# A change to a kernel

A Trainium2 kernel in raw Bass. Each change is traced through the code before it is run; then its result is given, and at the end why.

## The inputs

From the reference program:

~~~python
D_MODEL = 1024
BATCH = 1
SEQ = 256
DEPTH = 1
HEAD_DIM = 64
ROT_DIM = HEAD_DIM // 4
ROPE_THETA = 500000.0
NORM_EPS = 1e-6
NEG_INF = -1e30
BIG = 1e30
A_HEADS = 8
A_BLOCK = 256
A_TOPK = 3
A_QBLOCK = 64
B_HEADS = 8
B_KV_HEADS = 2
B_GROUP = B_HEADS // B_KV_HEADS
CMP_LEN = 32
CMP_STRIDE = 16
CMP_HIDDEN = 256
SLC_BLOCK = 64
SLC_TOPN = 16
WINDOW = 512
B_QBLOCK = 64
PEER_HEADS = 8
PEER_NKEYS = 128
PEER_N = PEER_NKEYS * PEER_NKEYS
PEER_QDIM = 256
PEER_HALF = PEER_QDIM // 2
PEER_TOPK = 16
PEER_CHUNK = 128
A_WIDTH = A_HEADS * HEAD_DIM
B_WIDTH = B_HEADS * HEAD_DIM
B_KV_WIDTH = B_KV_HEADS * HEAD_DIM
N_BRANCH = 2
IN_COLS = 3 * A_WIDTH + B_WIDTH + 6 * B_KV_WIDTH + 3 * B_HEADS + N_BRANCH * D_MODEL
DEPTH_2 = 2
CHUNK = 64
MEM_LEN = 256
SGU_BLOCK = 128
A_GROUPS = 4
A_WIDTH_2 = D_MODEL // 2
A_GROUP_DIM = A_WIDTH_2 // A_GROUPS
POOL_WINDOWS = (2, 4, 8, 16)
B_WIDTH_2 = D_MODEL // 2
B_GROUP_DIM = B_WIDTH_2 // len(POOL_WINDOWS)
C_WIDTH = D_MODEL
CONV_K = 3
def setup_inputs(seed=0):
    out = dict(first_inputs(seed))
    for name, value in second_inputs(seed + 1).items():
        if name != "x":
            out[name + "_2"] = value
    return out
def setup_inputs(seed=0):
    import zlib
    import numpy as np
    out = dict(_drawn_inputs(seed))
    spreads = {}
    factors = {'b_merge': 3.157,
     'a_q_g': 4.745,
     'a_k_g': 4.021,
     'b_q_g': 4.045,
     'b_kc_g': 6.275,
     'b_ks_g': 5.648,
     'b_kw_g': 5.597,
     'cmp_pos_k': 4.902,
     'cmp_k_b1': 8.0,
     'cmp_k_b2': 8.0,
     'cmp_v_b1': 5.91,
     'cmp_v_b2': 3.634,
     'sgu_ln_g_2': 7.22,
     'sgu_ln_b_2': 25.642,
     'sgu_b_2': 3.167,
     'ffn_conv_b_2': 8.0,
     'pool_scale_2': 3.466}
    for name, (base, spread) in spreads.items():
        noise = np.random.default_rng([zlib.crc32(name.encode()), seed]).standard_normal(out[name].shape)
        drawn = base * np.exp(spread * noise) if base else spread * noise
        out[name] = __import__('jax').numpy.asarray(drawn.astype(out[name].dtype))
    for name, factor in factors.items():
        out[name] = (out[name] * factor).astype(out[name].dtype)
    return out
~~~

## The kernel

This version passes the check below. Parts that the changes do not touch are left out, as marked.

~~~python
from contextlib import ExitStack
import numpy as np
import concourse.bass as bass
from concourse import mybir
F32 = mybir.dt.float32
F16 = mybir.dt.float16
U32 = mybir.dt.uint32
ALU = mybir.AluOpType
ACT = mybir.ActivationFunctionType
AXX = mybir.AxisListType.X
P = 128
D = 1024
KT = D // P
T = 256
TT = T // P
NEG = -1e30
NORM_EPS = 1e-6
LN_EPS = 1e-5
ALPHA = 4.0 ** 0.25
SLOT = 2048
RING = 4
HEAD = 64
ROT = 16
QSCALE = HEAD ** -0.5
PAIRS = 4
QK_COLS = 28 * HEAD
V_A = QK_COLS
V_B = V_A + 512
PROJ = V_B + 256
NCMP, CMP_LEN, CMP_STRIDE = 15, 32, 16
CJ = CMP_LEN // 2
# ... lines 32 to 48 stand in the diff
def v_fetch(m):
    return m + U_FIRST if m < PAIRS_HALF else m + CHUNKS
TOPK = 16
PH = 8
GSCALE = 4096.0
FT = 22
FT_TAIL = 4
FT_PAIRS = FT // 2 - FT_TAIL
def up_slot(j):
    split = 2 * FT_PAIRS + 2
    return j if j < 2 else 2 + 3 * ((j - 2) // 2) + j % 2 if j < split else 2 + 3 * FT_PAIRS + j - split
def up_bank(j):
    return j if j < 4 else j % 2 if j < 2 * FT_PAIRS + 2 else j % 4
def hid_place(j):
    return j % 4 if j < 2 * FT_PAIRS else 4 + j - 2 * FT_PAIRS
def turn_banks(n, i):
    if n < 2:
        return ((0, 1), (2, 3))[i] if n == 0 else ((4, 5), (0, 1))[i]
    return (0, 1) if i == 0 else (3, 5) if n == 5 else (4, 5)
XH = 4
XSCALE = 256.0 ** -0.5
SECTIONS = [("k0", 4), ("proj", 10), ("bc", 2), ("mgate_a", 4), ("cmp", 4), ("mgate_b", 4),
# ... lines 71 to 81 left out
for _name, _n in [("ident", P), ("causal", 2 * P), ("cmp_mask", TT * HEAD), ("any_cmp", TT),
# ... lines 83 to 85 left out
                  ("ffn_conv", 2 * FT * 4), ("c_conv", KT * 3), ("fold", HEAD), ("fold_b", SPARSE_B)]:
# ... lines 87 to 90 left out
N_FIRST = 704
# ... lines 92 to 111 left out
def build(nc, streams, small_d, first_d, second_d, mem_d, x_d, u_rows, v_rows, kv_scratch, out_d):
    ctx = ExitStack()
    with ctx:
# ... lines 115 to 118 left out
        ring = sb("ring", [P, RING, SLOT])
        xres = sb("xres", [P, TT, D])
        xT = sb("xT", [P, KT, T])
# ... lines 122 to 127 left out
        sel16 = sb("sel16", [P, 4, DENSE], F16)
# ... lines 129 to 131 left out
        zeros = sb("zeros", [P, P])
        pairs = sb("sparse_pairs", [P, 2, CHUNKS])
        dots = sb("sparse_dots", [P, 2, CHUNKS])
        H_WORDS = EXPERT_BLOCKS * DENSE
        ARENA = H_WORDS + (ROWS + 4) * D + KT * T + KT * T
        arena = sb("arena", [P, ARENA])
# ... lines 138 to 141 left out
        ident = sm("ident")
        class Area:
            at = 0
            def take(self, n):
                a, self.at = self.at, self.at + n
                assert self.at <= ARENA, self.at
                return arena[:, a:a + n]
        a1 = Area()
        first = a1.take(N_FIRST)
        w_bgate = first[:, 0:192].rearrange("p (k n) -> p k n", k=KT)
        keys = first[:, 192:448].rearrange("p (s n) -> p s n", s=2)
        cmp_w2 = first[:, 448:704].rearrange("p (k m n) -> p k m n", k=2, m=2)
# ... lines 154 to 183 left out
        v_stage = kv_stage[:, KT * T:].rearrange("p (i n) -> p i n", i=TT)
        assert a_kv.at <= mark_hid
        a2 = Area()
        a2.at = N_FIRST
        pqT = a2.take(16 * T).rearrange("p (j t) -> p j t", j=16)
        assert a2.at <= mark - TT * D
        a2.at = HALF_BLOCKS * DENSE
        sc = a2.take(TT * 16 * P).rearrange("p (i j n) -> p i j n", i=TT, j=16)
        cand = a2.take(8 * 256).rearrange("p (h n) -> p h n", h=PH)
        pick16 = cand.rearrange("p h n -> p (h n)").bitcast(F16)[:, 0:TOPK * TOPK * PH]\
            .rearrange("p (k a h) -> p k a h", k=TOPK, a=TOPK)
        top_v = a2.take(16 * TOPK).rearrange("p (j k) -> p j k", j=16)
        top_i = a2.take(16 * TOPK).rearrange("p (j k) -> p j k", j=16)
        top16 = a2.take(PH * TOPK).bitcast(F16).rearrange("p (s a h) -> p s a h", s=2, a=TOPK)
        val = a2.take(PH * TOPK).rearrange("p (h k) -> p h k", h=PH)
        pos_u = a2.take(PH * TOPK).rearrange("p (h k) -> p h k", h=PH)
        digit_u = a2.take(PH * TOPK).rearrange("p (h k) -> p h k", h=PH)
        digit16 = a2.take(PH * TOPK // 2).bitcast(F16).rearrange("p (k h) -> p k h", k=TOPK)
        gate = a2.take(PH * TOPK).rearrange("p (h k) -> p h k", h=PH)
        gate_r = a2.take(2 * PH).rearrange("p (s h) -> p s h", s=2)
# ... lines 204 to 217 stand in the diff
        second = a4.take(N_SECOND)
        def s2(name):
            a, n = SECOND[name]
            return second[:, a:a + n]
        sgu_w = s2("sgu_w").rearrange("p (g n) -> p g n", g=4)
        pool_w = s2("pool_w").rearrange("p (g n) -> p g n", g=4)
        sgu_ln = s2("sgu_ln").rearrange("p (s n) -> p s n", s=2)
        inv_count = s2("inv_count").rearrange("p (g t) -> p g t", g=4)
        ln_p = s2("ln").rearrange("p (l s n) -> p l s n", l=6, s=2)
        y2T = a4.take(8 * T).rearrange("p (j t) -> p j t", j=8)
        kv_all = a4.take(4 * KT * T)
        mark2 = a4.at
        u_sb = a4.take(TT * 512).rearrange("p (i n) -> p i n", i=TT)
        v_sb = a4.take(TT * 512).rearrange("p (i n) -> p i n", i=TT)
        PADT = 16 + T
        pool_a = a4.take(4 * PADT).rearrange("p (g t) -> p g t", g=4)
        pool_b = a4.take(4 * PADT).rearrange("p (g t) -> p g t", g=4)
        pool_c = a4.take(4 * PADT).rearrange("p (g t) -> p g t", g=4)
        a5 = Area()
        a5.at = mark2
# ... lines 238 to 279 left out
        x_wide_ready = sem("x_wide_ready")
# ... lines 281 to 286 left out
        pairs_staged, pairs_in = sem("pairs_staged"), sem("pairs_in")
        row_in = [sem(f"row_in_{b}") for b in range(ROWS)]
# ... lines 289 to 325 left out
        def _(pe):
# ... lines 327 to 348 left out
            def turn_tile(n, i):
# ... lines 350 to 354 left out
                for hf, bank in enumerate(turn_banks(n, i)):
                    for k in range(4):
                        c = (4 * hf + k) * P
                        ins = pe.transpose(ps[:, bank, k * P:(k + 1) * P], source[:, i, c:c + P], ident)
# ... lines 359 to 380 left out
            def tiles_in(n, weights, banks, between=None, after=None):
                held = []
                for i in range(TT):
# ... lines 384 to 388 left out
                    for s, bank in enumerate(banks):
# ... lines 390 to 395 left out
                        for t in range(2):
                            for k in range(KT):
                                ins = pe.matmul(ps[:, bank, t * T + i * P:t * T + (i + 1) * P],
                                                held[s][:, k * 2 * P + t * P:k * 2 * P + (t + 1) * P],
                                                xT[:, k, i * P:(i + 1) * P], start=(k == 0), stop=(k == KT - 1))
# ... lines 401 to 417 left out
            for c in range(5):
# ... lines 419 to 422 left out
                for kh in range(2):
                    w = slot("proj", 2 * c + kh)
                    token_major(w, 4 + 2 * (c % 2), xT, 4 * kh, 4, kh == 0, kh == 1)\
                        .then_inc(slot_done, 1)
            pe.wait_ge(first_in, 16)
            for i in range(TT):
                for k in range(KT):
                    ins = pe.matmul(ps[:, 0, 24 * i:24 * (i + 1)], xT[:, k, i * P:(i + 1) * P],
                                    w_bgate[:, k, :], start=(k == 0), stop=(k == KT - 1))
            ins.then_inc(bgate_psum, 1)
            for s in range(2):
                w = slot("bc", s)
                feature_major(w, 1 + s, xT).then_inc(slot_done, 1)
            for s in range(4):
# ... lines 437 to 441 left out
                feature_major(w, 3 if s % 2 == 0 else 0, xT).then_inc(slot_done, 1)
            pe.wait_ge(qkv_copied, 10)
            for u in range(7):
# ... lines 445 to 447 left out
                for j in range(2):
                    for i in range(TT):
                        c = (2 * u + j) * P
                        ins = pe.transpose(ps[:, 4 + u % 4, (2 * j + i) * P:(2 * j + i + 1) * P],
                                           qkv[:, i, c:c + P], ident)
# ... lines 453 to 494 left out
            def turn_probs(u):
# ... lines 496 to 500 left out
                for br in range(2 if kind == "moba" else 4):
                    for kt in range(i + 1):
                        ins = pe.transpose(ps[:, 4 + k // 4, (k % 4) * P:(k % 4 + 1) * P],
                                           prob[:, u % 2, br, kt * P:(kt + 1) * P], ident)
                        k += 1
                if kind == "nsa":
                    ins = pe.transpose(ps[:, 2 * (u % 2), 0:P], prob_c[:, u % 2, :], ident)
# ... lines 508 to 534 left out
            def fill(n):
# ... lines 536 to 539 left out
                if n < 4:
                    w = slot("mgate_b", n)
                    feature_major(w, 6, xT).then_inc(slot_done, 1)
# ... lines 543 to 561 left out
            for u in range(NU + 2):
                if u < NU:
# ... lines 564 to 569 left out
                    if u == 6:
                        pe.wait_ge(kc_ready, 1)
                        pe.transpose(ps[:, 5, P:2 * P], kc2, ident).then_inc(kcT_psum, 1)
# ... lines 573 to 590 left out
                if i == 0:
                    pe.wait_ge(merged_ready, 2 * s + 4 if s < 2 else 2 * s + 2)
            tiles_out(lambda s: slot("w_out", s), lambda k, i: mT[:, k, i * P:(i + 1) * P], 1, ready=merged, bank0=0)
            def key_scores(h):
                pe.wait_ge(pq_ready, h + 1)
                if h >= 2:
                    pe.wait_ge(keys_copied, h - 1)
                for i in range(TT):
                    for s in range(2):
                        ins = pe.matmul(ps[:, 6 + h % 2, (2 * i + s) * P:(2 * i + s + 1) * P],
                                        pqT[:, 2 * h + s, i * P:(i + 1) * P], keys[:, s, :],
                                        start=True, stop=True)
                ins.then_inc(keys_psum, 1)
            QUERY_BANKS = (4, 5, 2, 3, 4, 5, 4, 5)
            tiles_in(1, lambda s: slot("peer_q", s), QUERY_BANKS[0:4], after=key_scores)
            def sparse_rows():
                pe.wait_ge(pq_ready, 4)
                for k in range(KT):
                    for r in range(2):
                        pe.matmul(ps[HEAD * r:HEAD * (r + 1), k // 4, (k % 4) * P:(k % 4 + 1) * P],
                                  xT[:, k, T - SPARSE_A:T], ident, start=True, stop=True)
# ... lines 612 to 618 stand in the diff
                pe.wait_ge(pq_ready, h - 3 if h < 6 else h - 1)
                w = slot("peer_q", h)
                feature_major(w, QUERY_BANKS[h], xT).then_inc(slot_done, 1)
                key_scores(h - 1)
            pe.wait_ge(x_sparse_ready, 1)
            pe.wait_ge(x_ready, 2)
            for q in range(4):
                for k in (2 * q, 2 * q + 1):
                    for i in range(TT):
                        c = (k % 2) * T + i * P
                        ins = pe.transpose(ps[:, q, c:c + P], xres[:, i, k * P:(k + 1) * P], ident)
                ins.then_inc(xres_T_psum, 1)
            key_scores(PH - 1)
            pe.wait_ge(xres_T_ready, 2)
            base_u, base_v = START["peer_u"], START["peer_v"]
            def place_wait(place, turns):
                pe.wait_ge(loaded[place % RING], 16 * (place // RING + 1) + turns * 16)
                return ring[:, place % RING, :]
            def up_block(w, o, n, first=False):
                if not first:
                    pe.wait_ge(expert_gelu, n - 1)
                for k in range(KT):
                    ins = pe.matmul(ps[:, o % 2, 0:DENSE], w[:, (o % 2) * D + k * P:(o % 2) * D + (k + 1) * P],
                                    xT[:, k, 0:DENSE], start=(k == 0), stop=(k == KT - 1))
                ins.then_inc(slot_done if o % 2 else expert_psum, 1)
            def down_block(w, o, n, last=False):
                for k in range(KT):
                    c = (k % 2) * T
                    ins = pe.matmul(ps[:, 4 + k // 2, c:c + DENSE],
# ... lines 648 to 651 left out
            def gates(q, b, hf, first=False):
                pe.wait_ge(e_ready, q + 1)
                if not first:
                    pe.wait_ge(gates_applied, q - 1)
                for t in range(GROUP):
                    for part in range(2):
                        ins = pe.matmul(ps[:, 2 + b, t * HEAD:(t + 1) * HEAD], e2[:, b, t, :],
                                        e1[:, b, part, t, :], start=(part == 0), stop=(part == 1))
                ins.then_inc(gates_psum, 1)
            def up_turn(m, blocks, n0, turns, first=False):
                for o in range(blocks):
                    if o % 2 == 0:
                        w = place_wait(base_u + (n0 + o) // 2, turns)
                    up_block(w, o, m * blocks + n0 + o, first and o < 2)
            up_turn(0, 8, 0, 0, first=True)
            with pe.Fori(1, HALF_BLOCKS // 8 - 1) as m:
                up_turn(m, 8, 0, m)
            pe.wait_ge(xres_T_ready, 4)
            for n, i in enumerate(TILES):
                pe.wait_ge(routed_ready, n + 1)
                for j in range(4):
                    ins = pe.transpose(ps[:, 2 + n, j * P:(j + 1) * P], routed[:, i, j, :], ident)
                ins.then_inc(routed_psum, 1)
            up_turn(HALF_BLOCKS // 8 - 1, 8, 0, HALF_BLOCKS // 8 - 1)
            pe.wait_ge(sel_ready, 2)
            def mixed(hf):
                g = 0
                for o in range(HALF_BLOCKS):
                    place = (base_u, base_v)[hf] + (HALF_BLOCKS * (1 - hf) + o) // 2
                    if o % 2 == 0:
                        w = place_wait(place, 0)
                    if hf == 0:
                        up_block(w, o, HALF_BLOCKS + o)
# ... lines 685 to 691 stand in the diff
            pe.wait_ge(xres_T_ready, 4)
            pe.wait_ge(zeros_ready, 1)
            pe.wait_ge(gates_applied, GROUPS)
            for b in range(4):
                pe.matmul(ps[:, 4 + b, :], zeros[:], zeros[:].unsqueeze(1).to_broadcast([P, 4, P]),
                          start=True, stop=False, skip_group_check=True)
            mixed(1)
            def down_turn(m, turns, last=False):
                for o in range(8):
                    if o % 2 == 0:
                        w = place_wait(base_v + (HALF_BLOCKS + o) // 2, turns)
                    down_block(w, o, m * 8 + HALF_BLOCKS + o, last=False)
            pe.wait_ge(gates_applied, 2 * GROUPS)
            with pe.Fori(0, 7) as m:
                down_turn(m, m)
            down_turn(7, 7, last=True)
            pe.wait_ge(row_added, CHUNKS)
            for k in range(KT):
                for part, (name, n) in enumerate((("fold", SPARSE_A), ("fold_b", SPARSE_B))):
                    c = (k % 2) * T + (T - SPARSE_A, DENSE)[part]
                    pe.matmul(ps[:, 4 + k // 2, c:c + n], sparse_sum[:, part, k * P:(k + 1) * P], sm(name),
                              start=False, stop=True, skip_group_check=True)
            pe.transpose(ps[:, 0, 0:P], zeros[:], ident).then_inc(peer_psum, 1)
            pos[0] += EXPERT_BLOCKS
            pe.wait_ge(x2_ready, 4)
            for s in range(2):
                w = slot("ab_pool", s)
                feature_major(w, s, xT).then_inc(slot_done, 1)
            def ab_half(c):
                for kh in range(2):
                    w = slot("ab_vu", 2 * c + kh)
                    token_major(w, 4 + 2 * c, xT, 4 * kh, 4, kh == 0, kh == 1).then_inc(slot_done, 1)
            ab_half(0)
            pe.wait_ge(xb_copied, 2)
            for i in range(TT):
                for hf in range(2):
                    for k in range(4):
                        ins = pe.transpose(ps[:, 2 * i + hf, k * P:(k + 1) * P],
                                           xT[:, 4 * hf + k, i * P:(i + 1) * P], ident)
# ... lines 731 to 747 left out
            for i in range(TT):
                pe.wait_ge(ya_ready, i + 1)
                for g in range(4):
                    ins = pe.transpose(ps[:, 2 + i, g * P:(g + 1) * P], u_sb[:, i, g * P:(g + 1) * P], ident)
# ... lines 752 to 755 left out
            def cross(layer):
# ... lines 757 to 766 left out
                def xturn(i):
                    for b in range(2):
                        pe.wait_ge(xprob_ready, 4 * layer + 2 * i + b + 1)
                        for n in range(4):
                            ins = pe.transpose(ps[:, (4, 2)[i] + b, n * P:(n + 1) * P],
                                               xprob[:, 2 * b + n // 2, (n % 2) * P:(n % 2 + 1) * P], ident)
# ... lines 773 to 800 left out
            def feed_forward(layer):
                d0 = FT * layer
                name = f"ffn{layer}"
                def up(j, bank, free):
                    w = slot(name, up_slot(j))
                    pe.wait_ge(ffn_hid, free)
                    feature_major(w, bank, xT).then_inc(slot_done, 1)
# ... lines 808 to 836 left out
            for n in range(4, 12):
# ... lines 838 to 841 left out
                feature_major(w, 4 * (m % 2) + n % 3, xT).then_inc(slot_done, 1)
# ... lines 843 to 847 left out
        def _(act):
# ... lines 849 to 852 left out
            act.dma_start(first, first_d).then_inc(first_in, 16)
# ... lines 854 to 974 left out
                act.wait_ge(xres_T_psum, q + 1)
                act.copy(xres_T[:, 2 * q:2 * q + 2, :].rearrange("p k t -> p (k t)"), ps[:, q, :])\
                    .then_inc(xres_T_ready, 1)
            keys_copy(PH - 1)
            def expert_act(n, b, m):
                if b == 0:
                    act.wait_ge(expert_psum, m + 1)
                else:
                    act.wait_ge(slot_done, m + (START["peer_u"] + 1))
                act.activation(H[:, n, :], ps[:, b, 0:DENSE], ACT.Gelu_apprx_tanh).then_inc(expert_gelu, 1)
            g = gate.rearrange("p h k -> p (h k)")
            at = 0
            for i, stop in enumerate((2, 26)):
                with act.Fori(at, stop) as n:
                    for b in range(2):
                        expert_act(n * 2 + b, b, n)
                at = stop
                act.wait_ge(gate_shift, i + 1)
                act.activation(g, g, ACT.Exp).then_inc(gate_exp, 1)
            with act.Fori(at, HALF_BLOCKS // 2) as n:
# ... lines 995 to 1001 stand in the diff
            for c, dots_wanted, done in ((slice(0, PAIRS_HALF), PAIRS_HALF, dot_gelu),
                                         (slice(PAIRS_HALF, CHUNKS), CHUNKS, dot_gelu_b)):
                act.wait_ge(dot_ready, dots_wanted)
                act.activation(dots[:, 1, c], dots[:, 0, c], ACT.Gelu_apprx_tanh).then_inc(done, 1)
            def turned(n, i):
                act.wait_ge(xt_psum, 4 * n + 2 * i + 1)
                act.copy(xT[:, 0:4, i * P:(i + 1) * P],
                         ps[:, turn_banks(n, i)[0], :].rearrange("p (k t) -> p k t", k=4)).then_inc(xT_by_act, 1)
            act.wait_ge(arena_free, 1)
            for q in range(2):
                act.wait_ge(slot_done, START["ab_pool"] + q + 1)
                act.copy(pool_a[:, 2 * q:2 * q + 2, 16:PADT],
                         ps[:, q, :].rearrange("p (g t) -> p g t", g=2)).then_inc(xb_copied, 1)
            def ab_half(c):
                act.wait_ge(slot_done, START["ab_vu"] + 2 * c + 2)
                for i in range(TT):
                    ins = act.activation((v_sb, u_sb)[c][:, i, :], ps[:, 4 + 2 * c + i, :], ACT.Gelu_apprx_tanh)
                ins.then_inc(act_step, 1)
            ab_half(0)
            for q in range(4):
# ... lines 1022 to 1111 left out
        def _(dve):
            step = Count(dve, dve_step)
            link = step.link
            def rms_rows(n):
                g0 = SMALL["norm_g"][0] + KT * n
                for i in range(TT):
# ... lines 1118 to 1124 left out
                    for hf in range(2):
                        dve.wait_ge(xt_psum, 4 * n + 2 * i + hf + 1)
                        g = small[:, g0 + 4 * hf:g0 + 4 * hf + 4].unsqueeze(2).to_broadcast([P, 4, P])
                        dve.tensor_tensor(xT[:, 4 * hf:4 * hf + 4, i * P:(i + 1) * P],
# ... lines 1129 to 1131 left out
            dve.tensor_copy(iota_ah[:], sm("iota")[:, 0:TOPK].unsqueeze(2).to_broadcast([P, TOPK, PH]))
            dve.tensor_copy(iota16[:], sm("iota")).then_inc(iota_ready, 1)
            dve.memset(zeros[:], 0.0).then_inc(zeros_ready, 1)
# ... lines 1135 to 1137 left out
            def head_norm(grp):
# ... lines 1139 to 1151 left out
                for i in range(TT):
                    v = qkv[:, i, c0:c0 + w].rearrange("p (h d) -> p h d", h=nh)
                    rs = stat[:, 24 + i * nh:24 + (i + 1) * nh].unsqueeze(2).to_broadcast([P, nh, HEAD])
# ... lines 1155 to 1157 left out
                for i in range(TT):
                    if grp < 3:
                        v = qkv[:, i, c0:c0 + w].rearrange("p (h d) -> p h d", h=nh)
                        g = small[:, ga:ga + HEAD].unsqueeze(1).to_broadcast([P, nh, HEAD])
                    else:
                        v = qkv[:, i, c0:c0 + w].rearrange("p (s h d) -> p s h d", s=2, h=2)
                        g = small[:, ga:ga + 2 * HEAD].rearrange("p (s d) -> p s d", s=2)\
                            .unsqueeze(2).to_broadcast([P, 2, 2, HEAD])
# ... lines 1166 to 1169 left out
                for i in range(TT):
                    v = qkv[:, i, c0:c0 + w].rearrange("p (h d) -> p h d", h=nh)
                    for o in range(2):
                        s = small[:, sa + ROT * i + 8 * o:sa + ROT * i + 8 * o + 8]\
                            .unsqueeze(1).to_broadcast([P, nh, 8])
# ... lines 1175 to 1177 left out
                for i in range(TT):
                    v = qkv[:, i, c0:c0 + w].rearrange("p (h d) -> p h d", h=nh)
                    c = small[:, ca + ROT * i:ca + ROT * (i + 1)].unsqueeze(1).to_broadcast([P, nh, ROT])
# ... lines 1181 to 1188 left out
            for kv in range(2):
# ... lines 1190 to 1194 left out
                for g in range(2):
                    v = XT[:, 2 * kv + g, :].rearrange("p (n j z) -> p j n z", j=8, z=2)
                    for a in range(2):
                        pe_ = small[:, pa + 8 * a:pa + 8 * a + 8].unsqueeze(2).to_broadcast([P, 8, NCMP])
# ... lines 1199 to 1284 left out
            dve.wait_ge(kv_spilled, 16)
            for q in range(2):
                dve.wait_ge(slot_done, START["merge"] + 2 * q + 2)
                for j in range(4):
                    n = 4 * q + j
                    tmp = merge_tmp.rearrange("p (b t) -> p b t", b=2)
                    g = gT.rearrange("p (b j) t -> p b j t", b=2)[:, :, n, :]
                    link(dve.tensor_tensor(tmp, ps[:, 4 * q + j, :].rearrange("p (b t) -> p b t", b=2),
                                           g, ALU.mult))
                    link(dve.tensor_tensor(mT[:, n, :], tmp[:, 0, :], tmp[:, 1, :], ALU.add))
                    dve.memset(mark_cell[:], 0.0).then_inc(merged_ready, 1)
            def add_out(i):
                if i == 0:
                    dve.wait_ge(tile_psum, 1)
                else:
                    dve.wait_ge(slot_done, START["w_out"] + 4)
                for hf in range(2):
                    v = xres[:, i, 512 * hf:512 * (hf + 1)]
                    ins = dve.tensor_tensor(v, v, ps[:, 2 * i + hf, :], ALU.add)
                link(ins)
                dve.memset(mark_cell[:], 0.0).then_inc(x_ready, 1)
# ... lines 1306 to 1313 stand in the diff
            def best16(rows, src, vals, idx, between=0):
                for j in rows:
                    ins = dve.max(vals[:, j, 0:8], src[:, j, :])
                link(ins)
                row_dots(between)
                for j in rows:
                    ins = dve.max_index(idx[:, j, 0:8], vals[:, j, 0:8], src[:, j, :])
                link(ins)
                row_dots(between)
                for j in rows:
                    ins = dve.match_replace(src[:, j, :], vals[:, j, 0:8], src[:, j, :], -3e38)
                link(ins)
                row_dots(between)
                for j in rows:
                    ins = dve.max(vals[:, j, 8:16], src[:, j, :])
                link(ins)
                row_dots(between)
                for j in rows:
                    ins = dve.max_index(idx[:, j, 8:16], vals[:, j, 8:16], src[:, j, :])
                link(ins)
                row_dots(between)
            dots_done = [0]
            def row_dots(count):
                for m in range(dots_done[0], dots_done[0] + count):
                    f = u_fetch(m)
                    b = f % ROWS
                    dve.wait_ge(row_in[b], 16 * (f // ROWS + 1))
                    dve.tensor_tensor_reduce(fetched[:, b, :], fetched[:, b, :], x_sparse[:, m // PAIRS_HALF, :], 1.0, 0.0, ALU.mult, ALU.add,
# ... lines 1342 to 1345 left out
            def candidates(heads):
                tv = top_v.rearrange("p (h s) k -> p h s k", s=2)
                c4 = cand.rearrange("p h (a b) -> p h a b", a=TOPK)
                for h in heads:
                    ins = dve.tensor_tensor(c4[:, h], tv[:, h, 0, :].unsqueeze(2).to_broadcast([P, TOPK, TOPK]),
                                            tv[:, h, 1, :].unsqueeze(1).to_broadcast([P, TOPK, TOPK]), ALU.add)
                link(ins)
            def pick(i, h0, nh, between=0):
                hs = slice(h0, h0 + nh)
                wide = [P, TOPK, TOPK, nh]
                for n in range(2):
                    ins = dve.tensor_copy(top16[:, n, :, hs], ti.rearrange("p (h s) k -> p s k h", s=2)[:, n, :, hs])
                link(ins)
                pk, d16 = pick16[:, :, :, hs], digit16[:, :, hs]
                for n in range(2):
                    if n == 0:
                        link(dve.tensor_single_scalar(du[:, hs], pu[:, hs], 4, ALU.logical_shift_right))
                    else:
                        link(dve.tensor_single_scalar(du[:, hs], pu[:, hs], 15, ALU.bitwise_and))
                    link(dve.tensor_copy(d16, du[:, hs].rearrange("p h k -> p k h")))
                    row_dots(between)
                    link(dve.tensor_tensor(pk, d16.unsqueeze(2).to_broadcast(wide),
                                           iota_ah[:, :, hs].unsqueeze(1).to_broadcast(wide), ALU.is_equal))
                    link(dve.tensor_tensor(pk, pk, top16[:, n, :, hs].unsqueeze(1).to_broadcast(wide), ALU.mult))
                    for w in (8, 4, 2):
                        link(dve.tensor_tensor(pk[:, :, 0:w], pk[:, :, 0:w], pk[:, :, w:2 * w], ALU.add))
                    link(dve.tensor_tensor(routed[:, i, n, :].rearrange("p (h k) -> p k h", h=PH)[:, :, hs],
                                           pk[:, :, 0], pk[:, :, 1], ALU.add))
# ... lines 1374 to 1379 stand in the diff
                candidates([h])
                best16([h], cand, val, pu)
                if h == PH - 1:
                    shift_gates()
                if h % 4 == 3:
                    pick(1, h - 3, 4)
            dve.wait_ge(x_sparse_ready, 1)
            for turn_no, i in enumerate(TILES):
                if turn_no:
                    best16(range(16), sc[:, i], top_v, ti, 2)
                    candidates(range(PH))
                    best16(range(PH), cand, val, pu, 2)
                    shift_gates()
                    pick(i, 0, PH, 2)
                    row_dots(DOTS_ROUTING - dots_done[0])
                dve.wait_ge(gate_exp, turn_no + 1)
                link(dve.tensor_reduce(gate_r[:, 0, :], gate, AXX, ALU.add))
                link(dve.reciprocal(gate_r[:, 1, :], gate_r[:, 0, :]))
                link(dve.tensor_tensor(gate, gate, gate_r[:, 1, :].unsqueeze(2).to_broadcast([P, PH, TOPK]),
                                       ALU.mult))
                gf = gate.rearrange("p h k -> p (h k)")
                if i == 1:
                    up_rows, b_rows = slice(P - SPARSE_A, P), slice(P // 4, P // 2)
                    for dst, rows, h0, n in ((pairs, up_rows, 0, PAIRS_HALF),
                                             (pairs_out, up_rows, PAIRS_HALF, PAIRS_HALF),
                                             (pairs_out_b, b_rows, 0, P)):
# ... lines 1406 to 1418 left out
            def row_adds(count):
                for m in range(adds_done[0], adds_done[0] + count):
                    f, part = v_fetch(m), m // PAIRS_HALF
                    b = f % ROWS
                    dve.wait_ge(row_in[b], 16 * (f // ROWS + 1))
                    total = sparse_sum[:, part, :]
                    if m % PAIRS_HALF == 0:
# ... lines 1426 to 1433 left out
            for n, i in enumerate(TILES):
                dve.wait_ge(routed_psum, n + 1)
                w = min(P, DENSE - i * P)
# ... lines 1437 to 1440 left out
            def one_hots(g, q, b, hf, first=False):
                if not first:
                    dve.wait_ge(gates_psum, q - 1)
                def key(j, n):
                    return sel16[:, j, g * GROUP:(g + 1) * GROUP].unsqueeze(2).to_broadcast([P, GROUP, n])
                def numbers(a, n):
                    return iota16[:, a:a + n].unsqueeze(1).to_broadcast([P, GROUP, n])
                dve.tensor_tensor(e2[:, b], numbers(0, P), key(1, P), ALU.is_equal)
                link(dve.tensor_tensor(e_same[:, b], numbers(hf * HEAD, HEAD), key(0, HEAD), ALU.is_equal))
                gates_of = sel16[:, 2:4, g * GROUP:(g + 1) * GROUP].unsqueeze(3).to_broadcast([P, 2, GROUP, HEAD])
                dve.tensor_tensor(e1[:, b], e_same[:, b].unsqueeze(1).to_broadcast([P, 2, GROUP, HEAD]), gates_of,
                                  ALU.mult).then_inc(e_ready, 1)
            def apply_gates(g, q, b, hf):
                dve.wait_ge(gates_psum, q + 1)
                h = H[:, hf * HALF_BLOCKS:(hf + 1) * HALF_BLOCKS, g * GROUP:(g + 1) * GROUP]
                dve.scalar_tensor_tensor(h, h, 1.0 / GSCALE, ps[:, 2 + b, :].rearrange("p (t n) -> p n t", t=GROUP),
                                         ALU.mult, ALU.mult).then_inc(gates_applied, 1)
            def weigh(c, gelu, ready):
                dve.wait_ge(gelu, 1)
                dve.tensor_tensor(dots[:, 0, c], dots[:, 1, c], pairs[:, 1, c], ALU.mult).then_inc(ready, 1)
                dve.wait_ge(ready, 1)
# ... lines 1462 to 1479 stand in the diff
            row_adds(CHUNKS - adds_done[0])
            dve.wait_ge(peer_psum, 1)
            dve.memset(mark_cell[:], 0.0).then_inc(arena_free, 1)
            for q in range(4):
                dve.tensor_tensor(xT[:, 2 * q:2 * q + 2, :].rearrange("p k t -> p (k t)"),
                                  ps[:, 4 + q, :], xres_T[:, 2 * q:2 * q + 2, :].rearrange("p k t -> p (k t)"),
                                  ALU.add).then_inc(x2_ready, 1)
            def turned(n, i):
                dve.wait_ge(xt_psum, 4 * n + 2 * i + 2)
                dve.tensor_copy(xT[:, 4:8, i * P:(i + 1) * P],
                                ps[:, turn_banks(n, i)[1], :].rearrange("p (k t) -> p k t", k=4))\
                    .then_inc(xT_by_dve, 1)
            dve.wait_ge(second_early_in, 16)
            dve.memset(sgu_w[HEAD:P, :, 0:HEAD], 0.0)
            for a in (pool_a, pool_b, pool_c):
                ins = dve.memset(a[:, :, 0:16], 0.0)
            ins.then_inc(pads_zero, 1)
            dve.wait_ge(pads_zero, 1)
            dve.wait_ge(xb_copied, 2)
            link(dve.tensor_tensor(pool_b[:, :, 16:PADT], pool_a[:, :, 16:PADT], pool_a[:, :, 15:PADT - 1], ALU.add))
# ... lines 1500 to 1562 left out
            def cross(layer):
# ... lines 1564 to 1569 left out
                def xscale(i, b):
# ... lines 1571 to 1574 left out
                    dve.tensor_tensor(v, v, inv.unsqueeze(2).to_broadcast([P, 2, T]), ALU.mult)\
# ... lines 1576 to 1648 left out
        def _(pool):
# ... lines 1650 to 1673 left out
            pool.wait_ge(kc_square, 1)
            inv_root(stat[:, 41:42], stat[:, 40:41], 1, 1.0 / HEAD, NORM_EPS).then_inc(kc_rstd, 1)
            for n in range(1, 4):
                spill(n, kv_stage[:, HALF_KV * (n % 2):HALF_KV * (n % 2 + 1)])
            row_inverse(1)
            pool.wait_ge(pairs_staged, 3)
            pool.dma_start(pairs[0:SPARSE_A, :, 0:PAIRS_HALF], pairs_out[SPARSE_A:P]).then_inc(pairs_in, 16)
            pool.wait_ge(pairs_in, 16)
            pool.wait_ge(kv_spilled, 64)
            def fetch(table, m, b):
                pool.indirect_dma_start(
                    fetched[:, b, :], None, table,
                    bass.IndirectOffsetOnAxis(ap=pairs[:, 0, m:m + 1].bitcast(U32), axis=0),
                    bounds_check=EXPERT_BLOCKS * P - 1, oob_is_err=True).then_inc(row_in[b], 16)
            b_first = T - SPARSE - P
            def fetch_u(m):
                fetch(u_rows, m, u_fetch(m) % ROWS)
            def fetch_v(m):
                fetch(v_rows, m, v_fetch(m) % ROWS)
            for m in range(U_FIRST):
# ... lines 1694 to 1705 stand in the diff
                    pool.wait_ge(dot_ready, U_FIRST - ROWS + 1 + m)
                else:
                    pool.wait_ge(row_added, m - ROWS + 1)
                fetch_v(m)
            for m in range(U_FIRST, CHUNKS):
                if m < U_FIRST + ROWS:
                    pool.wait_ge(row_added, PAIRS_HALF - ROWS + 1 + m - U_FIRST)
                else:
                    pool.wait_ge(dot_ready, m - ROWS + 1)
                fetch_u(m)
            for m in range(PAIRS_HALF, CHUNKS):
                if m < PAIRS_HALF + ROWS:
                    pool.wait_ge(dot_ready, CHUNKS - ROWS + 1 + m - PAIRS_HALF)
                else:
                    pool.wait_ge(row_added, m - ROWS + 1)
                fetch_v(m)
            pool.wait_ge(arena_free, 1)
            pool.wait_ge(kv_spilled, 64)
            def load_ln(n):
                a = N_SECOND_EARLY + 2 * D * n
# ... lines 1726 to 1759 left out
def _stream(a):
# ... lines 1761 to 1767 left out
    proj = np.concatenate([cols["aq"], cols["ak"], bq, cols["bks"], cols["bkw"], cols["av"],
                           cols["bvs"], cols["bvw"]], 1)
    bc = np.concatenate([cols["bkc"].reshape(D, 2, HEAD), cols["bvc"].reshape(D, 2, HEAD)], 1)
# ... lines 1771 to 1796 left out
        up = a["ffn_w_up_2"][layer].reshape(D, 2, FT, P).transpose(0, 2, 1, 3).reshape(D, 2 * FT * P)
        up, down = _slots_feature(up), _slots_rows(a["ffn_w_down_2"][layer])
        order = [up[0:2]]
# ... lines 1800 to 1803 left out
    stream = np.concatenate(parts, 0)
    assert stream.shape == (SLOTS, P, SLOT), stream.shape
    return stream
def _small(a):
    out = np.zeros((P, N_SMALL), np.float32)
    def put(name, v):
        at, n = SMALL[name]
        out[:, at:at + n] = np.asarray(v).reshape(-1, n)
    row = np.arange(P)[:, None]
    tok = np.arange(TT)[None, :] * P + row
    put("ident", np.eye(P))
    put("causal", np.concatenate([np.zeros((P, P)), np.where(np.arange(P)[None, :] <= row, 0.0, NEG)], 1))
    n = np.arange(HEAD)[None, None, :]
    seen = (n < NCMP) & (CMP_STRIDE * n + CMP_LEN - 1 <= tok[:, :, None])
    put("cmp_mask", np.where(seen, 0.0, NEG).reshape(P, -1))
    put("any_cmp", (tok >= CMP_LEN - 1).astype(np.float32))
    inv = np.float32(500000.0) ** (-np.arange(0, ROT, 2, dtype=np.float32) / np.float32(ROT))
    ang = tok.astype(np.float32)[:, :, None] * inv
    c, s = np.cos(ang), np.sin(ang)
    put("rope_c", np.concatenate([c, c], 2).reshape(P, -1))
    put("rope_s", np.concatenate([-s, s], 2).reshape(P, -1))
    put("iota", np.arange(P)[None, :])
    put("norm_g", np.concatenate([a["norm1_g"][0].reshape(KT, P).T, a["norm2_g"][0].reshape(KT, P).T], 1))
    put("qk_g", np.concatenate([a[k][0] for k in ("a_q_g", "a_k_g", "b_q_g", "b_ks_g", "b_kw_g")])[None])
    put("kc_g", a["b_kc_g"])
    put("b_merge", a["b_merge"][0].reshape(16, P).T)
    put("pos", np.concatenate([a[k][0].reshape(CJ, P).T for k in ("cmp_pos_k", "cmp_pos_v")], 1))
    put("cmp_b1", np.concatenate([a[k][0].reshape(2, P).T for k in ("cmp_k_b1", "cmp_v_b1")], 1))
    put("cmp_b2", np.concatenate([a["cmp_k_b2"][0], a["cmp_v_b2"][0]])[None])
# ... lines 1833 to 1839 stand in the diff
    return out
def _first(a):
    bg = a["w_in"][0][:, 2816:2840].reshape(KT, P, 2, 4, 3)
    return np.ascontiguousarray(np.concatenate([
        bg.transpose(1, 0, 4, 3, 2).reshape(P, -1),
        a["peer_k1"][0].T, a["peer_k2"][0].T,
        a["cmp_k_w2"][0].reshape(2, P, HEAD).transpose(1, 0, 2).reshape(P, -1),
        a["cmp_v_w2"][0].reshape(2, P, HEAD).transpose(1, 0, 2).reshape(P, -1)], 1))
def _second(a):
    tok = np.arange(T) + 1
    inv = np.stack([np.float32(1) / np.minimum(tok, w).astype(np.float32) for w in (2, 4, 8, 16)])
    names = ["ln_mix", "ln_xa", "ln_ffn"]
    ln = np.concatenate([np.concatenate([a[f"{n}_g_2"][l], a[f"{n}_b_2"][l]]) for l in range(2) for n in names])
    return np.ascontiguousarray(np.concatenate([
        a["sgu_w_2"][0].transpose(2, 0, 1).reshape(P, -1),
        a["pool_w_2"][0].transpose(1, 0, 2).reshape(P, -1),
        np.broadcast_to(np.concatenate([a["sgu_ln_g_2"][0], a["sgu_ln_b_2"][0]])[None], (P, 1024)),
        np.broadcast_to(inv.reshape(1, -1), (P, 4 * T)),
        np.broadcast_to(ln[None], (P, ln.size))], 1))
def kernel(**inputs):
    import concourse.bacc as bacc
# ... lines 1861 to 1878 left out
~~~

## The check

Each version is built for the chip and then run in the instruction-level simulator with its race detector on. The run must end, and the outputs must be finite and agree with the reference within bounds. A version can fail by a data race, a semaphore race, a deadlock, NaN or inf, wrong values, a read of memory that it has not written, or a refusal by the build. The simulator fills memory that was never written with NaN and refuses most reads of bytes that still belong to an earlier tile.

## Change 1, to the kernel above

~~~diff
--- before.py
+++ after.py
@@ -32,17 +32,18 @@
 EXPERT_BLOCKS = 128
 HALF_BLOCKS = EXPERT_BLOCKS // 2
 SPARSE_A = 64
-SPARSE_B = 32
+SPARSE_B = 24
+SETS_B = P // SPARSE_B
 SPARSE = SPARSE_A + SPARSE_B
 DENSE = T - SPARSE
 GROUP = 8
 GROUPS = DENSE // GROUP
 PAIRS_HALF = 64
-PAIRS_QUARTER = 32
-CHUNKS = PAIRS_HALF + PAIRS_QUARTER
+PAIRS_B = -(-P // SETS_B)
+CHUNKS = PAIRS_HALF + PAIRS_B
 DOTS_ROUTING = 36
 DOTS_FIRST = 46
-ROWS = 6
+ROWS = 5
 U_FIRST = 86
 def u_fetch(m):
     return m if m < U_FIRST else m + PAIRS_HALF
@@ -204,14 +205,14 @@
         gate16 = a2.take(PH * TOPK // 2)
         routed = a2.take(TT * 4 * P).rearrange("p (i j n) -> p i j n", i=TT, j=4)
         pairs_out = a2.take(2 * PAIRS_HALF).rearrange("p (s m) -> p s m", s=2)
-        pairs_out_b = a2.take(2 * P).rearrange("p (s m) -> p s m", s=2)
+        pairs_out_b = a2.take(2 * SETS_B * PAIRS_B).rearrange("p (s m) -> p s m", s=2)
         assert a2.at <= H_WORDS
         a3 = Area()
         a3.at = H_WORDS
         fetched = a3.take(ROWS * D).rearrange("p (b n) -> p b n", b=ROWS)
         x_sparse = a3.take(2 * D).rearrange("p (s n) -> p s n", s=2)
         sparse_sum = a3.take(2 * D).rearrange("p (s n) -> p s n", s=2)
-        x_wide = sparse_sum[:, 1, :].rearrange("p (k e t) -> p k e t", k=KT, e=P // SPARSE_B)
+        x_wide = sparse_sum[:, 1, :].rearrange("p (k n) -> p k n", k=KT)
         xres_T = a3.take(KT * T).rearrange("p (k t) -> p k t", k=KT)
         H = arena[:, 0:H_WORDS].rearrange("p (n t) -> p n t", n=EXPERT_BLOCKS)
         a4 = Area()
@@ -612,7 +613,7 @@
                 pe.wait_ge(x_wide_ready, KT)
                 for k in range(KT):
                     ins = pe.matmul(ps[:, 2 + k // 4, (k % 4) * P:(k % 4 + 1) * P],
-                                    x_wide[:, k].rearrange("p e t -> p (e t)"), ident, start=True, stop=True)
+                                    x_wide[:, k], ident, start=True, stop=True)
                 ins.then_inc(x_sparse_psum, 1)
             sparse_rows()
             for h in range(4, PH):
@@ -685,7 +686,7 @@
                     else:
                         down_block(w, o, o)
                     while g < GROUPS and g * (HALF_BLOCKS - 2) <= o * GROUPS:
-                        gates(hf * GROUPS + g, g % 2, hf, first=(hf == 0 and g < 2))
+                        gates(hf * GROUPS + g, (hf * GROUPS + g) % 2, hf, first=(hf == 0 and g < 2))
                         g += 1
                 assert g == GROUPS
             mixed(0)
@@ -995,7 +996,7 @@
                 for b in range(2):
                     expert_act(n * 2 + b, b, n)
             act.wait_ge(sel_ready, 2)
-            act.wait_ge(pairs_in, 16 * (1 + P // SPARSE_B))
+            act.wait_ge(pairs_in, 16 * (1 + SETS_B))
             with act.Fori(HALF_BLOCKS // 2, EXPERT_BLOCKS // 2) as n:
                 for b in range(2):
                     expert_act(n * 2 + b, b, n)
@@ -1306,8 +1307,10 @@
             rms_rows(1)
             dve.wait_ge(xT_by_dve, 8)
             for k in range(KT):
-                dve.tensor_copy(x_wide[:, k], xT[:, k, DENSE:DENSE + SPARSE_B].unsqueeze(1)
-                                .to_broadcast([P, P // SPARSE_B, SPARSE_B])).then_inc(x_wide_ready, 1)
+                dve.memset(x_wide[:, k, SETS_B * SPARSE_B:], 0.0)
+                dve.tensor_copy(x_wide[:, k, 0:SETS_B * SPARSE_B].rearrange("p (e t) -> p e t", e=SETS_B),
+                                xT[:, k, DENSE:DENSE + SPARSE_B].unsqueeze(1)
+                                .to_broadcast([P, SETS_B, SPARSE_B])).then_inc(x_wide_ready, 1)
             ti = top_i.bitcast(U32)
             pu = pos_u.bitcast(U32)
             du = digit_u.bitcast(U32)
@@ -1374,6 +1377,8 @@
             def shift_gates():
                 dve.tensor_tensor(gate, val, val[:, :, 0:1].to_broadcast([P, PH, TOPK]), ALU.subtract)\
                     .then_inc(gate_shift, 1)
+            dve.memset(pairs_out_b[P // 4:P // 2, :, P:], 0.0)
+            dve.memset(pairs[3 * P // 4:P, :, PAIRS_HALF:], 0.0)
             for h in range(PH):
                 dve.wait_ge(keys_copied, h + 1)
                 best16(range(2 * h, 2 * h + 2), sc[:, 1], top_v, ti)
@@ -1462,18 +1467,18 @@
             for hf in range(2):
                 dve.wait_ge(expert_gelu, HALF_BLOCKS * (hf + 1))
                 if hf:
-                    dve.wait_ge(pairs_in, 16 * (1 + P // SPARSE_B))
+                    dve.wait_ge(pairs_in, 16 * (1 + SETS_B))
                     weigh(slice(0, PAIRS_HALF), dot_gelu, weight_ready)
                 for g in range(GROUPS):
                     q = hf * GROUPS + g
-                    one_hots(g, q, g % 2, hf, first=(hf == 0 and g < 2))
+                    one_hots(g, q, q % 2, hf, first=(hf == 0 and g < 2))
                     if g:
-                        apply_gates(g - 1, q - 1, (g - 1) % 2, hf)
+                        apply_gates(g - 1, q - 1, (q - 1) % 2, hf)
                     if hf == 0:
                         row_dots(DOTS_FIRST + (U_FIRST - DOTS_FIRST) * (g + 1) // GROUPS - dots_done[0])
                     else:
                         row_adds(2)
-                apply_gates(GROUPS - 1, (hf + 1) * GROUPS - 1, (GROUPS - 1) % 2, hf)
+                apply_gates(GROUPS - 1, (hf + 1) * GROUPS - 1, ((hf + 1) * GROUPS - 1) % 2, hf)
             row_adds(PAIRS_HALF - adds_done[0])
             row_dots(CHUNKS - dots_done[0])
             weigh(slice(PAIRS_HALF, CHUNKS), dot_gelu_b, weight_b_ready)
@@ -1694,12 +1699,12 @@
                 if m >= ROWS:
                     pool.wait_ge(dot_ready, m - ROWS + 1)
                 if m == PAIRS_HALF:
-                    pool.wait_ge(pairs_in, 16 * (1 + P // SPARSE_B))
+                    pool.wait_ge(pairs_in, 16 * (1 + SETS_B))
                 fetch_u(m)
                 if m == 3:
-                    for e in range(P // SPARSE_B):
+                    for e in range(SETS_B):
                         pool.dma_start(pairs[SPARSE_B * e:SPARSE_B * (e + 1), :, PAIRS_HALF:],
-                                       pairs_out_b[b_first:b_first + SPARSE_B, :, PAIRS_QUARTER * e:PAIRS_QUARTER * (e + 1)])\
+                                       pairs_out_b[b_first:b_first + SPARSE_B, :, PAIRS_B * e:PAIRS_B * (e + 1)])\
                             .then_inc(pairs_in, 16)
             for m in range(PAIRS_HALF):
                 if m < ROWS:
@@ -1833,7 +1838,7 @@
     put("pool_scale", a["pool_scale_2"][0].reshape(4, P).T)
     put("sgu_b", a["sgu_b_2"][0].T)
     put("fold", np.concatenate([np.eye(HEAD), np.eye(HEAD)]))
-    put("fold_b", np.concatenate([np.eye(SPARSE_B)] * (P // SPARSE_B)))
+    put("fold_b", np.concatenate([np.eye(SPARSE_B)] * SETS_B + [np.zeros((P - SETS_B * SPARSE_B, SPARSE_B))]))
     fc = np.concatenate([a["ffn_conv_w_2"], a["ffn_conv_b_2"][:, None, :]], 1)
     put("ffn_conv", fc.reshape(2, 4, FT, P).transpose(3, 0, 2, 1).reshape(P, -1))
     put("c_conv", a["c_conv_w_2"][0].reshape(3, KT, P).transpose(2, 1, 0).reshape(P, -1))
~~~

### Trace

1. The diff, in order.
 - Constants: SPARSE_B 24, SETS_B 5, SPARSE 88, DENSE 168, GROUPS 21, PAIRS_B 26, CHUNKS 90, ROWS 5; U_FIRST stays 86.
 - `pairs_out_b` becomes 2*130 words; `x_wide` becomes [P, KT, 128].
 - PE: the `x_wide` operand; gates parity `(hf * GROUPS + g) % 2`, banks 2 and 3.
 - ACT: `pairs_in` target 16*(1+5)=96.
 - DVE: `x_wide` memset plus copy of 120 columns; two memsets on `pairs_out_b` and `pairs`; parity from `q`.
 - Pool: `pairs_in` target and five DMAs of 24 rows, 26 columns.
 - Host: `fold_b` is five identities and 8 zero rows.

2. Space. H_WORDS goes from 128*160=20480 to 128*168=21504, up 1024. ROWS falling by one takes 1024 words off, so ARENA does not change. In `a2`, the start is 64*168=10752. Adding sc 4096, cand 2048, top_v and top_i 512, top16 128, val/pos_u/digit_u 384, digit16 64, gate 128, gate_r 16, gate16 64, routed 1024, pairs_out 128 and pairs_out_b 260 gives 19604, under 21504. The assertion holds.

3. Does `x_wide` stay correct? Columns 0..119 hold five copies of tokens 168..191, and 120..127 are zero. The memset precedes the copy in the strict FIFO of VectorE, and they touch disjoint columns. The copy carries `x_wide_ready`, and PE waits for KT. 5*24=120 matches the rearrange. Closed.

4. Do the partitions of pairs work? `b_first` = 256-88-128 = 40, so rows 40..63 are read, inside `b_rows` 32..63. Columns run to 26*5=130; `pairs_out_b` 128 and 129 come from the memset on partitions 32..63. Destinations are 24e..24e+23, the last 96..119. The memset of `pairs[96:128, :, 64:]` gives rows 120..127 index 0 and weight 0. It overlaps the DMA rows 96..119, but is earlier on VectorE than the staging; Pool holds the DMAs behind `pairs_staged` 3, whose increments stand in left-out lines. The starts 32 and 96 are quadrant starts. Whether an older tenant of `pairs_out_b`'s arena words is still live lies in left-out lines; nothing printed shows a clash.

5. Gate parity with 21 groups. At hf=0 the last q is 20, buffer 0; at hf=1, q=21 takes buffer 1. `one_hots` waits `gates_psum` >= q-1 = 20, so gates 19, the last user of buffer 1, is complete. PE waits `gates_applied` >= 20, so bank 3 was read for q=19. Apply takes `(q - 1) % 2`, and the final one 41 % 2 = 1 matches. The PE loop reaches g=20 when 20*62=1240 <= o*21, at o=60, so the assertion g == 21 holds. Parity is consistent.

6. PSUM columns. Each down half-bank is 256 columns: dense 0..167, `fold_b` 168..191, `fold` 192..255. They tile exactly. `sel16` widths are 128 and 40.

7. Fetch numbering. `u_fetch(m)` is m for m<86, so 0..85. `v_fetch(m)` is m+86 for m<64, so 86..149. u 86..89 give 150..153. v 64..89 give m+90 = 154..179. The order matches Pool's loops, and buffers are f % 5.

8. Reuse of `fetched`, first passes. u m=5 waits `dot_ready` >= 1: fetch 0 used. v m=0 is fetch 86, prior fetch 81, and waits `dot_ready` >= 86-5+1 = 82: dot 81 done. v m=63 is fetch 149, prior 144 = v 58, waits `row_added` >= 59. Right.

9. Second u pass. m=86 is fetch 150, buffer 0, prior fetch 145 = v 59, waits `row_added` >= 64-5+1 = 60. m=89 is fetch 153, buffer 3, prior 148 = v 62, waits `row_added` >= 63. Right, but this pass has only 4 fetches for 5 buffers.

10. Last v pass. m=64 is fetch 154, buffer 154 % 5 = 4. The prior tenant is fetch 149, also buffer 4, which is v 63, an accumulated row and not a dot. The wait is `pool.wait_ge(dot_ready, CHUNKS - ROWS + 1 + m - PAIRS_HALF)` = 86, a count of dots. Does dot 85 say anything about row 63? VectorE finishes dots 0..85 in half 0, by `DOTS_FIRST + (U_FIRST - DOTS_FIRST) * (g + 1) // GROUPS`, whose last value is 86. Row adds come in half 1. So the wait is long satisfied.

11. Could another wait cover row 63? The strongest `row_added` wait before is 63 in step 9, which means rows 0..62. Row 63 needs 64. No Pool wait on `row_in`, and `pairs_in` and `kv_spilled` are older. So the DMA of v 64 into `fetched[:, 4]` is unordered with VectorE's read of v 63 there. Nor is it ordered with v 63's own landing; the Trainium skill's DMA page says two DMAs through the same engine are not ordered. The passing code had CHUNKS 96 and ten u fetches against six buffers, so the last prior tenant of each was a dot.

12. Consequences on `row_in[4]`. v 63 is awaited at 16*(149//5+1)=480, and v 64 brings 496. With both in flight, increments of v 64 can fill up 480, a semaphore hazard as well. For m=65, fetch 155 has prior 150 = u 86 and waits `dot_ready` >= 87: right. m=68 waits 90, prior 153 = u 89. m=69 waits `row_added` >= 65, prior fetch 154 = v 64. Only m=64 is open.

13. Deadlock check. VectorE does 42 adds in half 1, then 22 more to 64, then dots 86..89, then weighs. Pool's waits 60..63 are met by these adds, and 87..90 by these dots. No cycle appears.

14. Weighing. The layout, padding and parity all close. The open place is the hand-over from v 63 to v 64 in buffer 4, where a dot count stands where a row count is needed. It holds whatever the timing, since no edge exists. The write against VectorE's read is the direct fault. The shared `row_in[4]` is the second candidate label; wrong values would need the overlap to occur. The forecast is a data race on `fetched`.

Verdict before the run: it fails with a data race (chance of passing: 5 in 100).

### Result

The version failed with a data race.

~~~text
RaceCondition: Single-core race (core 0)
WRITE(arena) without proper synchronization with prior op WRITE(arena) that updates row_in_4 to 480, but this WRITE only waited on row_in_4 >= 464. Both are SDMA packets (numbered per (queue, engine) ring, over the whole run, in the order their producers registered them): prior is packets on SWDGE queue 0 (qPoolDynamic) engines 0,1,2,3,4,5,6,7,8,9,10,11,12,13,14,15 (#159 on engine 0); current is packets on SWDGE queue 0 (qPoolDynamic) engines 0,1,2,3,4,5,6,7,8,9,10,11,12,13,14,15 (#164 on engine 0): same ring (engine 0), but no packet from #159 up to (not including) #164 carries DMB or WB, and [cut]
Prior Instruction I-10427 :  PL DMACopy out=[dt.float32@arena_set+25600:[[34816, 128], [1, 1024]]] in=[dt.float32@v_rows_set:[[1024, 16384], [1, 1024]], dt.uint32@sparse_pairs_set+63:[[180, 128], [1, 1]], R[Pool_val_16383_10425]] queue=qPoolDynamic mode=Copy oob_is_err=True cce_op=AluOpType.bypass single_packet=False ant_dge_precooked=False  update:S[row_in_4]+=16
Current Instruction I-10447 :  PL DMACopy out=[dt.float32@arena_set+25600:[[34816, 128], [1, 1024]]] in=[dt.float32@v_rows_set:[[1024, 16384], [1, 1024]], dt.uint32@sparse_pairs_set+64:[[180, 128], [1, 1]], R[Pool_val_16383_10445]] queue=qPoolDynamic mode=Copy oob_is_err=True cce_op=AluOpType.bypass single_packet=False ant_dge_precooked=False  update:S[row_in_4]+=16
~~~

## Trying a fix

Steps 10 to 12 found it. The prior DMA, column 63 of `pairs` with `row_in_4` to 480, is v 63; the current one, column 64, is v 64, which waited on 464 only. Needed before v 64: `row_added` at 64. The message is cut after "WB, and".

~~~diff
--- before.py
+++ after.py
@@ -1719,4 +1719,5 @@
                     pool.wait_ge(dot_ready, m - ROWS + 1)
                 fetch_u(m)
+            pool.wait_ge(row_added, PAIRS_HALF)
             for m in range(PAIRS_HALF, CHUNKS):
                 if m < PAIRS_HALF + ROWS:
~~~

VectorE adds row 63 only after `row_in_4` reaches 480, so `row_added` at 64 orders both that landing and that read before v 64. The wait cannot deadlock: u 86 to 89 are already issued, and VectorE reaches 64 adds before it asks for v 64. Fetches 155 to 158 keep their right dot counts. What remains is a later fault that this race hid, in the padding or the fold; the recount shows none. Chance of passing: 88 in 100.

The patched version passed the check.

The pass confirms that the missing order was the hand-over of buffer 4 to v 64; the patched version was not run on a chip. The patch cures the fault. It adds no more order than the buffer needs: v 64 can no longer be in flight before row 63 is added, which reuse requires anyway, and v 65 to v 68 keep their dot counts. No other printed hand-over needs mending.

## Why change 1 failed

Here a slot of `fetched` may be refilled only behind a wait that covers its previous tenant. In the last v pass, the dot count covers the first `ROWS` fetches only if `CHUNKS - U_FIRST >= ROWS`. The code had 10 against 6; the change made it 4 against 5, so one slot still held a row of the v pass before.

A chip would be exposed too. The Trainium skill's DMA page says that the writes of two DMAs on one queue are not ordered, and that two in flight on one semaphore can let a wait pass early. VectorE may also still be reading row 63. Not run on a chip.

The trace in hindsight. The forecast before the first run was right. Steps 10 and 11 decided it: the first named a row as the tenant where the wait counts dots, the second closed the other waits and already named the missing order against the earlier landing. The message reports that write against write. Step 14 ranks VectorE's read first, which is likely also unordered but is not the pair printed. Step 4 rested on left-out lines for the staging and for older tenants of `pairs_out_b`; the pass of the patched version settles those doubts in the simulator. The `row_in[4]` hazard of step 12 is gone in the patched version, since `row_added` at 64 also covers the landing of v 63.

To carry over. When ring depth or pass lengths change in a buffer ring shared by alternating streams, recompute the previous tenant of every slot at each hand-over: waits on the preceding stream's counter, counted `ROWS` back as here, cover all of the slots only if that stream's pass had at least as many fetches as there are slots.
